# A change to a kernel

A Trainium2 kernel in raw Bass. Each change is traced through the code before it is run; then its result is given, and at the end why.

## The inputs

From the reference program:

~~~python
D_MODEL = 1024
BATCH = 1
SEQ = 256
DEPTH = 2
N_A_LAYERS = DEPTH // 2
N_B_LAYERS = DEPTH - N_A_LAYERS
A_HEADS = 16
A_HEAD_DIM = D_MODEL // A_HEADS
MOBA_BLOCK = 256
MOBA_TOPK = 3
MOBA_QCHUNK = 64
B_HEADS = 8
B_HEAD_DIM = D_MODEL // (2 * B_HEADS)
B_QBLOCK = 128
D_FF = 128 * (-(-8 * D_MODEL // (3 * 128)))
CONV_WIDTH = 3
ROPE_THETA = 500000.0
ROPE_FRACTION = 4
LN_EPS = 1e-5
SUBLN_EPS = 1e-5
DEEPNORM_ALPHA = (2 * DEPTH) ** 0.25
DEEPNORM_BETA = (8 * DEPTH) ** -0.25
kernel_name = "yoco_moba_diffattn_convffn_deepnorm"
_drawn_inputs = setup_inputs
def setup_inputs(seed: int = 0) -> dict:
    key = jax.random.key(seed)
    ks = jax.random.split(key, 16)
    D = D_MODEL
    f32 = jnp.float32
    nrm = lambda k, shape, s: jax.random.normal(k, shape, f32) * s
    x = jax.random.normal(ks[0], (BATCH, SEQ, D), f32)
    offsets = jax.random.randint(ks[1], (BATCH, 1), 0, 1024, dtype=jnp.int32)
    positions = offsets + jnp.arange(SEQ, dtype=jnp.int32)[None, :]
    qkv_scale = jnp.concatenate([jnp.ones((2 * D,), f32), jnp.full((D,), DEEPNORM_BETA, f32)])
    a_w_qkv = nrm(ks[2], (N_A_LAYERS, D, 3 * D), D ** -0.5) * qkv_scale
    a_w_o = nrm(ks[3], (N_A_LAYERS, D, D), D ** -0.5 * DEEPNORM_BETA)
    kv_scale = jnp.concatenate([jnp.ones((D,), f32), jnp.full((D,), DEEPNORM_BETA, f32)])
    w_kv_shared = nrm(ks[4], (D, 2 * D), D ** -0.5) * kv_scale
    b_w_q = nrm(ks[5], (N_B_LAYERS, D, D), D ** -0.5)
    b_w_o = nrm(ks[6], (N_B_LAYERS, D, D), D ** -0.5 * DEEPNORM_BETA)
    b_lambda = nrm(ks[7], (N_B_LAYERS, 4, B_HEAD_DIM), 0.1)
    b_subln_g = 1.0 + nrm(ks[8], (N_B_LAYERS, 2 * B_HEAD_DIM), 0.02)
    ln_g = 1.0 + nrm(ks[9], (DEPTH, 2, D), 0.02)
    ln_b = nrm(ks[10], (DEPTH, 2, D), 0.02)
    ffn_w_in = nrm(ks[11], (DEPTH, D, 2 * D_FF), D ** -0.5)
    ffn_conv_w = nrm(ks[12], (DEPTH, CONV_WIDTH, D_FF), CONV_WIDTH ** -0.5)
    ffn_conv_b = nrm(ks[13], (DEPTH, D_FF), 0.01)
    ffn_w_out = nrm(ks[14], (DEPTH, D_FF, D), D_FF ** -0.5 * DEEPNORM_BETA)
    return {"x": x, "positions": positions, "a_w_qkv": a_w_qkv, "a_w_o": a_w_o,
            "w_kv_shared": w_kv_shared, "b_w_q": b_w_q, "b_w_o": b_w_o,
            "b_lambda": b_lambda, "b_subln_g": b_subln_g, "ln_g": ln_g, "ln_b": ln_b,
            "ffn_w_in": ffn_w_in, "ffn_conv_w": ffn_conv_w, "ffn_conv_b": ffn_conv_b,
            "ffn_w_out": ffn_w_out}
def setup_inputs(seed=0):
    import zlib
    import numpy as np
    out = dict(_drawn_inputs(seed))
    spreads = {}
    factors = {'b_subln_g': 23.923, 'ffn_conv_b': 8.0}
    for name, (base, spread) in spreads.items():
        noise = np.random.default_rng([zlib.crc32(name.encode()), seed]).standard_normal(out[name].shape)
        drawn = base * np.exp(spread * noise) if base else spread * noise
        out[name] = __import__('jax').numpy.asarray(drawn.astype(out[name].dtype))
    for name, factor in factors.items():
        out[name] = (out[name] * factor).astype(out[name].dtype)
    return out
~~~

## The kernel

This version passes the check below. Parts that the changes do not touch are left out, as marked.

~~~python
import math
from contextlib import ExitStack
import concourse.bass as bass
import numpy as np
from concourse import mybir
F32 = mybir.dt.float32
F32R = mybir.dt.float32r
I32 = mybir.dt.int32
ALU = mybir.AluOpType
ACT = mybir.ActivationFunctionType
AX = mybir.AxisListType
# ... lines 12 to 17 stand in the diff
TWO_PI = 2.0 * math.pi
ROUND = 1.5 * 2.0 ** 23
def two_pi_pieces():
    rest, pieces = TWO_PI, []
# ... lines 22 to 27 left out
STEPS = {
# ... lines 29 to 39 left out
    "pv": ("PE", 0.7),
    "square": ("ACT", 0.7),
    "mean": ("DVE", 0.15),
    "subln": ("DVE", 0.5),
# ... lines 44 to 50 stand in the diff
TURN_FILLS = ("qkT", "probT", "outT")
HOP = 0.12
PATIENCE = {"split_hi": 4.0, "split_lo": 4.0, "drain": 1.0, "rope": 2.0}
def mixer_schedule(layer, first_chunk):
    A = layer == 0
    after = {}
# ... lines 57 to 67 stand in the diff
        c = chunk(*step[1:3]) if step[0] == "proj" else first_chunk + 12 + step[1] // 2
        uses[c] = step
    pair = lambda m: m // 2 if A else m
    for c in range(first_chunk + RING, first_chunk + 17):
        for half in range(2):
# ... lines 73 to 81 left out
    for cg in range(6):
        after[("drain", cg)] = [("proj", cg, 7, 1)]
        if cg + 2 < 6:
            after[("proj", cg + 2, 0, 0)].append(("drain", cg))
        if cg % 3 < 2:
            after[("rope", cg)] = [("drain", cg)]
            for f in range(2):
                after[("qkT", cg, f)] = [("rope", cg)]
# ... lines 90 to 96 stand in the diff
        add(("mask", m), ("scores", m), ("exp", m - 2))
        if m >= 2:
            after[("scores", m)].append(("mask", m - 2))
        add(("exp", m), ("mask", m), ("probT", m - 4 if A else m // 2 - 2))
        k = m if A else m // 2
        if A or m % 2:
# ... lines 103 to 105 left out
            add(("pv", k), ("probT_out", k), ("drain", 3 * g + 2), ("out_lo", pair(k) - 1) if A else ("subln", k - 1))
            if not A:
# ... lines 108 to 110 left out
                add(("outT", k), ("subln", k))
            if not A or m % 2:
                add(("out_hi", pair(k)), ("pv", k) if A else ("outT", k))
# ... lines 114 to 120 stand in the diff
    for kind, steps in kinds.items():
        if kind not in ("proj", "wo"):
            steps.sort()
    order = {"PE": [], "ACT": [], "DVE": []}
    free = dict.fromkeys(order, 0.0)
# ... lines 126 to 144 left out
        for kind, steps in waiting.items():
# ... lines 146 to 157 left out
        engine, takes = STEPS[step[0]]
# ... lines 159 to 161 left out
        free[engine] = end[step] = start + takes
# ... lines 163 to 165 left out
        elif step[0] in ("qkT_out", "probT_out") or not A and step[0] == "out_lo":
            turn_bank_free = end[step]
    return order
def yoco_trunk(nc, x, positions, a_w_qkv, a_w_o, w_kv_shared, b_w_q, b_w_o, b_lambda, b_subln_g,
               ln_g, ln_b, ffn_w_in, ffn_conv_w, ffn_conv_b, ffn_w_out, out):
    SEQ, D = x.shape[1], x.shape[2]
    LAYERS = ln_g.shape[0]
    DFF = ffn_w_out.shape[1]
    ST, KT = SEQ // P, D // P
    FT = DFF // P
    GROUPS = FT // 2
    HALF = D // 2
    ALPHA = (2 * LAYERS) ** 0.25
# ... lines 179 to 182 left out
    QKV_CHUNKS, WO_CHUNKS = 12, 4
    LAYER_CHUNKS = QKV_CHUNKS + WO_CHUNKS + 3 * GROUPS
    CHUNKS = LAYERS * LAYER_CHUNKS
    MAPS = 16
# ... lines 187 to 189 left out
    fill_of = {fill: n for n, fill in enumerate(fills)}
    def ffn_chunk(layer, i, which):
        base = layer * LAYER_CHUNKS + QKV_CHUNKS + WO_CHUNKS
# ... lines 193 to 198 stand in the diff
        def sem(name):
            return ctx.enter_context(nc.semaphore(name))
        raw = [sb(f"raw{s}", [P, CHUNK]) for s in range(RING)]
        w_hi = [sb(f"w_hi{s}", [P, CHUNK], F32R) for s in range(RING)]
        w_lo = [sb(f"w_lo{s}", [P, CHUNK], F32R) for s in range(RING)]
        xs = sb("xs", [P, ST, D])
# ... lines 205 to 210 stand in the diff
        oT_lo = sb("oT_lo", [P, KT, SEQ], F32R)
        masked = sb("masked", [P, 2, 3 * P])
        probs = sb("probs", [P, 4, 3 * P])
# ... lines 214 to 221 left out
        conv = sb("conv", [P, 2, SEQ])
        gelu = sb("gelu", [P, 2, SEQ])
        hidden = sb("hidden", [P, 2, SEQ])
        hT_hi = [sb(f"hT_hi{b}", [P, 2, SEQ], F32R) for b in range(2)]
        hT_lo = [sb(f"hT_lo{b}", [P, 2, SEQ], F32R) for b in range(2)]
# ... lines 227 to 230 left out
        stats = sb("stats", [P, ST, 2, 6])
# ... lines 232 to 235 left out
        ident = sb("ident", [P, P])
        causal = sb("causal", [P, 3 * P])
        zeros = sb("zeros", [P, 4 * P], F32R)
# ... lines 239 to 260 left out
        wide = [bank(f"wide{b}") for b in range(4)]
# ... lines 262 to 265 left out
        up_bank, gate_bank = side[0:2], side[2:4]
        raw_in = [sem(f"raw_in{s}") for s in range(RING)]
        hi_done, lo_done, chunk_used = sem("hi_done"), sem("lo_done"), sem("chunk_used")
# ... lines 269 to 271 left out
        angle_done, sines_done, lam_dot_done, lam_exp_done = (
            sem("angle_done"), sem("sines_done"), sem("lam_dot_done"), sem("lam_exp_done"))
        pool_step, act_step, dve_step = sem("pool_step"), sem("act_step"), sem("dve_step")
        xT_filled, xhi_done, xlo_done = sem("xT_filled"), sem("xhi_done"), sem("xlo_done")
        cols_filled, cols_drained = sem("cols_filled"), sem("cols_drained")
        proj_drained, rope_done = sem("proj_drained"), sem("rope_done")
        turn_filled, turn_drained = sem("turn_filled"), sem("turn_drained")
        scores_done, max_done, exp_done, norm_done = (
            sem("scores_done"), sem("max_done"), sem("exp_done"), sem("norm_done"))
# ... lines 281 to 288 stand in the diff
        @block.sync
        def _(sp):
            def load_x(st):
                sp.dma_start(xs[:, st, :], x[0, st * P:(st + 1) * P, :]).then_inc(x_in[st], 16)
            load_x(0)
            def load(c, slot, dst, src):
                if not isinstance(c, int) or c >= RING:
                    sp.wait_ge(lo_done, c - RING + 1)
                sp.dma_start(dst(raw[slot][:, :]), src).then_inc(raw_in[slot], 16)
            for layer in range(LAYERS):
                base = layer * LAYER_CHUNKS
                for cg in range(6):
                    g, mat = divmod(cg, 3)
                    if layer == 0:
                        w, col = a_w_qkv[0], mat * D + g * HALF
                    else:
# ... lines 305 to 313 stand in the diff
                    c = base + QKV_CHUNKS + t
                    load(c, c % RING, lambda r: r.rearrange("p (k n) -> p k n", k=2),
                         wo[2 * P * t:2 * P * (t + 1), :].rearrange("(k p) n -> p k n", p=P))
# ... lines 317 to 339 left out
        def _(pool):
# ... lines 341 to 367 left out
            for n in range(2 * LAYERS):
                if n % 2 == 0:
                    if n:
                        pool.wait_ge(norm_x_done, 4 * n)
# ... lines 372 to 374 left out
                if n == 2:
                    for p in range(MAPS // 2):
                        pool.wait_ge(mean_sq_done, p + 1)
# ... lines 378 to 383 stand in the diff
        @block.scalar
        def _(act):
            def split_hi(c, slot, round_of, parts=(slice(0, CHUNK),), last=True):
                act.wait_ge(raw_in[slot], round_of)
                if not isinstance(c, int) or c >= RING:
                    act.wait_ge(chunk_used, c - RING + 1)
                for part in parts:
                    ins = nc.scalar.activation(w_hi[slot][:, part], raw[slot][:, part], ACT.Copy)
                if last:
                    ins.then_inc(hi_done, 1)
            def split_static(c, half=None):
                part = slice(0, CHUNK) if half is None else slice(half * CHUNK // 2, (half + 1) * CHUNK // 2)
                if c < CHUNKS:
                    split_hi(c, c % RING, 16 * (c // RING + 1), (part,), half != 0)
            def xT_hi_part(n, fills=range(4)):
                for f in fills:
                    act.wait_ge(xT_filled, 4 * n + f + 1)
                    st, half = divmod(f, 2)
# ... lines 402 to 412 stand in the diff
            act.wait_ge(lam_dot_done, 1)
            nc.scalar.activation(lam_exp[:, :], lam_dot[:, :], ACT.Exp).then_inc(lam_exp_done, 1)
            for layer in range(LAYERS):
                base = layer * LAYER_CHUNKS
                for kind, m, *rest in schedule[layer]["ACT"]:
# ... lines 418 to 467 left out
                    elif kind == "out_hi" and layer == 0:
                        act.wait_ge(pv_done, 2 * m + 2)
                        nc.scalar.activation(oT_hi[:, m, :], out_bank[:, 0:SEQ], ACT.Copy).then_inc(ohi_done, 1)
                    elif kind == "out_hi":
# ... lines 472 to 497 stand in the diff
                    for tt in range(2):
                        act.wait_ge(conv_done, 2 * t + tt + 1)
# ... lines 500 to 520 stand in the diff
                    xT_hi_part(2 * layer + 2, (0, 1))
                    split_static(base + LAYER_CHUNKS + 1)
                    split_static(base + LAYER_CHUNKS + 2)
                    xT_hi_part(2 * layer + 2, (2, 3))
        @block.vector
        def _(dve):
            steps = {"n": 0, "i": None, "from": 0, "per": 0}
            def link(ins):
                steps["n"] += 1
                ins.then_inc(dve_step, 1)
# ... lines 531 to 537 stand in the diff
                                              ALU.subtract)
                if last:
                    ins.then_inc(lo_done, 1)
            def split_static(c, half=None):
                part = slice(0, CHUNK) if half is None else slice(half * CHUNK // 2, (half + 1) * CHUNK // 2)
                if c < CHUNKS:
                    split_lo(c, c % RING, part, half != 0)
            def xT_lo_part(n, fills):
                for f in fills:
                    dve.wait_ge(xhi_done, 4 * n + f + 1)
                    st, half = divmod(f, 2)
                    part = (slice(None), slice(4 * half, 4 * half + 4), slice(st * P, (st + 1) * P))
# ... lines 550 to 569 stand in the diff
                if st == 0:
                    dve.wait_ge(norm_in, 32 * (n // 2 + 1))
                for half in range(2):
                    cols = slice(half * HALF, (half + 1) * HALF)
                    last = nc.vector.scalar_tensor_tensor(xs[:, st, cols], xs[:, st, cols], moments[:, st, 0:1],
                                                          gain[:, n % 2, cols], ALU.subtract, ALU.mult)
                link(last)
                dve.wait_ge(std_done, ST * n + st + 1)
                for half in range(2):
# ... lines 579 to 589 stand in the diff
            for st in range(ST):
                last = nc.vector.tensor_scalar(angle[:, st, :], freq[:, :], pos_f[:, st:st + 1], None, ALU.mult)
            link(last)
# ... lines 593 to 626 left out
            for layer in range(LAYERS):
                base = layer * LAYER_CHUNKS
                for kind, m, *rest in schedule[layer]["DVE"]:
# ... lines 630 to 692 left out
                    elif kind == "out_lo":
                        dve.wait_ge(ohi_done, 8 * layer + m + 1)
                        if layer == 0:
                            nc.vector.tensor_tensor(oT_lo[:, m, :], out_bank[:, 0:SEQ], oT_hi[:, m, :].bitcast(F32),
                                                    ALU.subtract).then_inc(olo_done, 1)
                        else:
                            nc.vector.scalar_tensor_tensor(oT_lo[:, m, :], turn_bank[:, 0:SEQ], sub_gain[:, 0:1],
                                                           oT_hi[:, m, :].bitcast(F32), ALU.mult,
                                                           ALU.subtract).then_inc(turn_drained, 1)
# ... lines 702 to 742 stand in the diff
                        dve.wait_ge(hhi_done, 2 * t + tt + 1)
                        nc.vector.tensor_tensor(hT_lo[b][:, tt, :], hidden[:, tt, :], hT_hi[b][:, tt, :].bitcast(F32),
# ... lines 745 to 760 stand in the diff
                if layer + 1 < LAYERS:
                    xT_lo_part(2 * layer + 2, (0, 1))
                    split_static(base + LAYER_CHUNKS + 1)
# ... lines 764 to 770 left out
        def _(pe):
            def product(dst, a_hi, a_lo, b_hi, b_lo, start, stop):
                nc.tensor.matmul(dst, a_hi, b_hi, start=start, stop=False, skip_group_check=True)
                nc.tensor.matmul(dst, a_hi, b_lo, start=False, stop=False, skip_group_check=True)
                return nc.tensor.matmul(dst, a_lo, b_hi, start=False, stop=stop, skip_group_check=True)
            def x_transposes(n, fills=range(4)):
                for f in fills:
                    st, half = divmod(f, 2)
                    if n == 0:
                        pe.wait_ge(x_in[st], 16)
                        pe.wait_ge(consts_done, 1)
                    else:
                        pe.wait_ge(norm_x_done, 4 * (n - 1) + f + 1)
                    for k in range(4):
# ... lines 785 to 791 stand in the diff
                    j = MAPS * layer + m
# ... lines 793 to 803 stand in the diff
                        cols = slice((kt % 4) * HALF, (kt % 4 + 1) * HALF)
                        rs = slice(st * P, (st + 1) * P)
                        last = product(wide[2 * (cg % 2) + st][:, :], xT_hi[:, kt, rs], xT_lo[:, kt, rs],
                                       w_hi[c % RING][:, cols], w_lo[c % RING][:, cols], kt == 0, kt == KT - 1)
                        if kt % 4 == 3 and st == 1:
                            last.then_inc(chunk_used, 1)
                    elif kind == "qkT":
                        cg, f = m, rest[0]
# ... lines 812 to 877 left out
                    elif kind == "outT":
                        pe.wait_ge(head_done, m + 1)
                        pe.wait_ge(turn_drained, fill_of[(1, "outT", m)])
                        for st in range(ST):
# ... lines 882 to 890 stand in the diff
                                pe.wait_ge(turn_drained, fill_of[(1, "outT", kt)] + 1)
                            if kt % 2 == 0:
                                pe.wait_ge(lo_done, c + 1)
# ... lines 894 to 912 stand in the diff
                        for kt in range(KT):
                            cols = slice(kt * 2 * P + tt * P, kt * 2 * P + (tt + 1) * P)
# ... lines 915 to 955 stand in the diff
    from concourse import bacc
    from concourse.bass_utils import run_bass_kernel_spmd
    nc = bacc.Bacc("TRN2", target_bir_lowering=False, num_devices=1)
    arrays, args = {}, []
    for name in _INS:
        a = np.ascontiguousarray(inputs[name])
        arrays[f"in_{name}"] = a
        args.append(nc.dram_tensor(f"in_{name}", a.shape, mybir.dt.from_np(a.dtype), kind="ExternalInput").ap())
    shape = inputs["x"].shape
    args.append(nc.dram_tensor("out_0", shape, F32, kind="ExternalOutput").ap())
# ... lines 966 to 968 left out
~~~

## The check

Each version is built for the chip and then run in the instruction-level simulator with its race detector on. The run must end, and the outputs must be finite and agree with the reference within bounds. A version can fail by a data race, a semaphore race, a deadlock, NaN or inf, wrong values, a read of memory that it has not written, or a refusal by the build. The simulator fills memory that was never written with NaN and refuses most reads of bytes that still belong to an earlier tile. The race detector takes semaphore waits and drains, with what follows from them, as order. Queue order serves between TensorE's matmuls and transposes, except in the row-tile case below; on another engine it does not order a compute instruction's write after an earlier compute instruction's read, whatever the distance. It also counts as data races, when nothing orders them, two engines on one PSUM bank and 32-partition quadrant, reads included; two matmuls from different row tiles of one tiling mode into one bank and quadrant; and two Pool instructions in which different Q7 cores both read or both write the same 16 partitions, the cores being counted from each operand's start partition. A wait on an engine's compute instruction covers its earlier compute instructions. Most reads of SBUF or PSUM bytes last written under another tensor's name are refused, padding included.

## Change 1, to the kernel above

~~~diff
--- before.py
+++ after.py
@@ -12,6 +12,8 @@
 P = 128
 RING = 3
 CHUNK = 2048
+FIRST = 3
+PIECES = 4
 MASKED = -1e30
 SUM_EPS = 1e-5
 ROPE_THETA = 500000.0
@@ -44,7 +46,7 @@
     "outT": ("PE", 0.2),
     "out_hi": ("ACT", 0.3),
     "out_lo": ("DVE", 0.4),
-    "wo": ("PE", 1.3),
+    "wo": ("PE", 0.65),
     "split_hi": ("ACT", 0.96),
     "split_lo": ("DVE", 1.15),
 }
@@ -57,11 +59,14 @@
     def add(step, *needs):
         after[step] = [n for n in needs if n in after]
     chunk = lambda cg, kt: first_chunk + 2 * cg + kt // 4
-    products = [("proj", 0, kt, 0) for kt in range(8)] + [("proj", 1, kt, 0) for kt in range(4)]
-    products += [("proj", 0, kt, 1) for kt in range(8)] + [("proj", 1, kt, 1) for kt in range(4)]
+    ahead = [] if A else [("proj", 1, kt, 0) for kt in range(4)]
+    products = [("proj", 0, kt, 0) for kt in range(8)] + ahead + [("proj", 0, kt, 1) for kt in range(8)]
+    products += [("proj", 1, kt, st) for kt in range(4) for st in range(2) if ("proj", 1, kt, st) not in ahead]
     products += [("proj", cg, kt, st) for cg in range(1, 6) for kt in range(4 if cg == 1 else 0, 8) for st in range(2)]
-    products += [("wo", kt, st) for kt in range(4) for st in range(2)]
-    products += [("wo", kt, st) for st in range(2) for kt in range(4, 8)]
+    products += [("wo", kt, st, half) for kt in range(4) for st in range(2) for half in range(2)]
+    products += [("wo", kt, 0, half) for half in range(2) for kt in range(4, 8)]
+    products += [("wo", kt, 1, half) for kt in range(4, 6) for half in range(2)]
+    products += [("wo", kt, 1, half) for half in range(2) for kt in range(6, 8)]
     previous = None
     uses = {}
     for step in products:
@@ -90,7 +95,7 @@
                 after[("qkT_out", cg, f)] = [("qkT", cg, f)]
             if cg >= 3:
                 after[("drain", cg)].append(("qkT", cg - 3, 1))
-    after[("wo", 0, 0)].append(("drain", 5))
+    after[("wo", 0, 0, 0)].append(("drain", 5))
     for m in range(16):
         g, f = m // 8, m // 4 % 2
         after[("scores", m)] = [("qkT_out", 3 * g, f), ("qkT_out", 3 * g + 1, f)]
@@ -114,7 +119,8 @@
                 add(("out_lo", pair(k)), ("out_hi", pair(k)))
     for kt in range(8):
         for st in range(2):
-            after[("wo", kt, st)].append(("out_lo", kt))
+            for half in range(2):
+                after[("wo", kt, st, half)].append(("out_lo", kt))
     kinds = {}
     for step in after:
         kinds.setdefault(step[0], []).append(step)
@@ -193,6 +199,10 @@
         if which == 2:
             return base + 3 * i + 2 if isinstance(i, int) and i == GROUPS - 1 else base + 3 * i + 4
         return base + 3 * i - 1 + which if not isinstance(i, int) or i > 0 else base + which
+    def up_of(first, tt):
+        return wide[2][:, tt * SEQ:(tt + 1) * SEQ] if first else up_bank[tt][:, 0:SEQ]
+    def gate_of(first, tt):
+        return wide[3][:, tt * SEQ:(tt + 1) * SEQ] if first else gate_bank[tt][:, 0:SEQ]
     with ExitStack() as ctx:
         def sb(name, shape, dt=F32):
             return ctx.enter_context(nc.sbuf_tensor(name, shape, dt))
@@ -205,6 +215,7 @@
         xT_hi = sb("xT_hi", [P, KT, SEQ], F32R)
         xT_lo = sb("xT_lo", [P, KT, SEQ], F32R)
         rows = [sb("q_rows", [P, ST, HALF]), sb("k_rows", [P, ST, HALF])]
+        token_rows = rows[0]
         headT = [sb("qT", [P, KT, SEQ]), sb("kT", [P, KT, SEQ])]
         v_rows = sb("v_rows", [P, ST, D])
         oT_hi = sb("oT_hi", [P, KT, SEQ], F32R)
@@ -281,8 +292,12 @@
         pv_done, squares_done, eps_done, mean_sq_done, rms_done, head_done = (
             sem("pv_done"), sem("squares_done"), sem("eps_done"), sem("mean_sq_done"), sem("rms_done"), sem("head_done"))
         ohi_done, olo_done = sem("ohi_done"), sem("olo_done")
-        y0_done, var_done, std_done, norm_x_done = sem("y0_done"), sem("var_done"), sem("std_done"), sem("norm_x_done")
+        y_done, var_done, std_done, norm_x_done = sem("y_done"), sem("var_done"), sem("std_done"), sem("norm_x_done")
         up0_done, gate0_done = sem("up0_done"), sem("gate0_done")
+        first_in = [sem(f"first_in{c}") for c in range(FIRST)]
+        hi_pieces, lo_pieces = sem("hi_pieces"), sem("lo_pieces")
+        tokens_done, tokens_out, first_up_done, first_gate_done = (
+            sem("tokens_done"), sem("tokens_out"), sem("first_up_done"), sem("first_gate_done"))
         tap_done, conv_done, gelu_done, hidden_done = sem("tap_done"), sem("conv_done"), sem("gelu_done"), sem("hidden_done")
         hhi_done, hlo_done = sem("hhi_done"), sem("hlo_done")
         block = ctx.enter_context(nc.Block())
@@ -305,9 +320,15 @@
                         w, col = (b_w_q[0], g * HALF) if mat == 0 else (w_kv_shared, (mat - 1) * D + g * HALF)
                     for h in range(2):
                         c = base + 2 * cg + h
-                        load(c, c % RING, lambda r: r.rearrange("p (k n) -> p k n", k=4),
-                             w[4 * P * h:4 * P * (h + 1), col:col + HALF].rearrange("(k p) n -> p k n", p=P))
-                        if c == 0:
+                        src = w[4 * P * h:4 * P * (h + 1), col:col + HALF].rearrange("(k p) n -> p k n", p=P)
+                        if c < FIRST:
+                            sp.dma_start(raw[c][:, 0:CHUNK // 2].rearrange("p (k n) -> p k n", k=2),
+                                         src[:, 0:2, :]).then_inc(first_in[c], 16)
+                            sp.dma_start(raw[c][:, CHUNK // 2:CHUNK].rearrange("p (k n) -> p k n", k=2),
+                                         src[:, 2:4, :]).then_inc(raw_in[c], 16)
+                        else:
+                            load(c, c % RING, lambda r: r.rearrange("p (k n) -> p k n", k=4), src)
+                        if c == 1:
                             load_x(1)
                 wo = (a_w_o if layer == 0 else b_w_o)[0]
                 for t in range(WO_CHUNKS):
@@ -378,6 +399,14 @@
                         nc.gpsimd.tensor_tensor(rms_inv[:, p % 2, :], mean_sq[:, p % 2, :], minus_half[:, :],
                                                 ALU.pow).then_inc(rms_done, 1)
                 for st in range(ST):
+                    if n % 2 == 0 and st == 1:
+                        c = (n // 2) * LAYER_CHUNKS + QKV_CHUNKS + WO_CHUNKS + 1
+                        pool.wait_ge(hi_done, c + 1)
+                        pool.wait_ge(lo_done, c)
+                        for part in (slice(0, CHUNK // 2), slice(CHUNK // 2, CHUNK)):
+                            last = nc.gpsimd.tensor_tensor(w_lo[c % RING][:, part], raw[c % RING][:, part],
+                                                           w_hi[c % RING][:, part].bitcast(F32), ALU.subtract)
+                        last.then_inc(lo_done, 1)
                     pool.wait_ge(var_done, ST * n + st + 1)
                     nc.gpsimd.tensor_tensor(std_inv[:, st:st + 1], var_eps[:, st:st + 1], minus_half[:, 0:1],
                                             ALU.pow).then_inc(std_done, 1)
@@ -402,11 +431,19 @@
                     nc.scalar.activation(xT_hi[:, 4 * half:4 * half + 4, st * P:(st + 1) * P],
                                          side[f][:, :].rearrange("p (k q) -> p k q", k=4),
                                          ACT.Copy).then_inc(xhi_done, 1)
-            xT_hi_part(0, (0, 1))
-            split_static(0)
+            def first_piece(c, q):
+                act.wait_ge(*((first_in[c], 16) if q < PIECES // 2 else (raw_in[c], 16)))
+                part = slice(q * CHUNK // PIECES, (q + 1) * CHUNK // PIECES)
+                nc.scalar.activation(w_hi[c][:, part], raw[c][:, part], ACT.Copy).then_inc(
+                    hi_pieces if q < PIECES - 1 else hi_done, 1)
+            for fill in range(2):
+                xT_hi_part(0, (fill,))
+                first_piece(0, fill)
+            for c, q in ((0, 2), (0, 3), (1, 0), (1, 1), (1, 2), (1, 3)):
+                first_piece(c, q)
             xT_hi_part(0, (2, 3))
-            split_static(1)
-            split_static(2)
+            for q in range(PIECES):
+                first_piece(2, q)
             act.wait_ge(angle_done, 1)
             nc.scalar.activation(sines[:, 0], angle[:, :, :], ACT.Sin)
             nc.scalar.activation(sines[:, 1], angle[:, :, :], ACT.Sin, scale=0.5).then_inc(sines_done, 1)
@@ -472,26 +509,37 @@
                         act.wait_ge(turn_filled, fill_of[(1, "outT", m)] + 1)
                         nc.scalar.activation(oT_hi[:, m, :], turn_bank[:, 0:SEQ], ACT.Copy,
                                              scale=sub_gain[:, 0:1]).then_inc(ohi_done, 1)
-                xT_hi_part(2 * layer + 1)
-                split_static(base + QKV_CHUNKS + WO_CHUNKS + 1)
-                split_static(base + QKV_CHUNKS + WO_CHUNKS + 2)
+                c = base + QKV_CHUNKS + WO_CHUNKS
+                split_static(c + 1, 0)
+                xT_hi_part(2 * layer + 1, (0, 1))
+                split_static(c + 1, 1)
+                split_static(c + 2)
+                xT_hi_part(2 * layer + 1, (2, 3))
                 def ffn_group(i, peeled):
                     t = GROUPS * layer + i
                     cu, cg = ffn_chunk(layer, i, 0), ffn_chunk(layer, i, 1)
-                    at = 1 if peeled == "loop" else i
+                    at = 2 if peeled == "loop" else i
+                    first = peeled == "first"
                     slot_u, slot_g = ffn_chunk(layer, at, 0) % RING, ffn_chunk(layer, at, 1) % RING
                     def split_after(c, slot):
                         if peeled == "loop":
-                            first = ffn_chunk(layer, 1, 0) + {slot_u: 0, slot_g: 1}.get(slot, 2) + RING
-                            split_hi(c + RING, slot, 16 * (first // RING + 1) + 16 * (i - 1))
+                            loop_first = ffn_chunk(layer, 2, 0) + {slot_u: 0, slot_g: 1}.get(slot, 2) + RING
+                            split_hi(c + RING, slot, 16 * (loop_first // RING + 1) + 16 * (i - 2))
                         else:
                             split_static(c + RING)
+                    if first:
+                        for st in range(ST):
+                            act.wait_ge(*((tokens_done, layer + 1) if st == 0 else (chunk_used, cg + 1)))
+                            nc.scalar.activation(token_rows[:, st, :], wide[st][:, :], ACT.Copy).then_inc(tokens_out, 1)
+                            split_after((cu, cg)[st], (slot_u, slot_g)[st])
                     for tt in range(2):
-                        if tt == 0:
-                            act.wait_ge(up0_done, t + 1)
+                        if first:
+                            act.wait_ge(first_up_done, layer + 1)
+                        elif tt == 0:
+                            act.wait_ge(up0_done, t - layer)
                         else:
                             act.wait_ge(chunk_used, cu + 1)
-                        nc.scalar.activation(conv[:, tt, :], up_bank[tt][:, 0:SEQ], ACT.Identity,
+                        nc.scalar.activation(conv[:, tt, :], up_of(first, tt), ACT.Identity,
                                              scale=conv_cols[:, layer, bass.ds(2 * FT + 2 * i + tt, 1)],
                                              bias=conv_cols[:, layer, bass.ds(3 * FT + 2 * i + tt, 1)]
                                              ).then_inc(tap_done, 1)
@@ -500,21 +548,23 @@
                         if peeled == "loop" or t > 0:
                             act.wait_ge(hidden_done, 2 * t + tt - 1)
                         nc.scalar.activation(gelu[:, tt, :], conv[:, tt, :], ACT.Gelu_apprx_tanh).then_inc(gelu_done, 1)
-                    split_after(cu, slot_u)
-                    if peeled != "last":
-                        split_after(cg, slot_g)
+                    if not first:
+                        split_after(cu, slot_u)
+                        if peeled != "last":
+                            split_after(cg, slot_g)
                     into = hT_hi[1 if peeled == "last" else 0]
                     for tt in range(2):
                         act.wait_ge(hidden_done, 2 * t + tt + 1)
-                        if tt == 0 and peeled == "loop":
+                        if tt == 0 and peeled in ("second", "loop"):
                             act.wait_ge(chunk_used, cg + 2)
                         nc.scalar.activation(into[:, tt, :], hidden[:, tt, :], ACT.Copy).then_inc(hhi_done, 1)
                     if peeled == "last":
                         split_after(cg, slot_g)
-                    if peeled == "loop":
+                    if peeled in ("second", "loop"):
                         split_after(cg + 1, (slot_g + 1) % RING)
                 ffn_group(0, "first")
-                with act.Fori(1, GROUPS - 1) as i:
+                ffn_group(1, "second")
+                with act.Fori(2, GROUPS - 1) as i:
                     ffn_group(i, "loop")
                 ffn_group(GROUPS - 1, "last")
                 if layer + 1 < LAYERS:
@@ -531,7 +581,7 @@
                 if steps["i"] is None:
                     dve.wait_ge(dve_step, steps["n"])
                 else:
-                    dve.wait_ge(dve_step, steps["n"] + (steps["i"] - 1) * steps["per"])
+                    dve.wait_ge(dve_step, steps["n"] + (steps["i"] - 2) * steps["per"])
             def split_lo(c, slot, part=slice(0, CHUNK), last=True):
                 dve.wait_ge(hi_done, c + 1)
                 ins = nc.vector.tensor_tensor(w_lo[slot][:, part], raw[slot][:, part], w_hi[slot][:, part].bitcast(F32),
@@ -550,20 +600,19 @@
                     nc.vector.tensor_tensor(xT_lo[part], side[f][:, :].rearrange("p (k q) -> p k q", k=4),
                                             xT_hi[part].bitcast(F32), ALU.subtract).then_inc(xlo_done, 1)
             def residual(n, st):
-                if st == 0:
-                    dve.wait_ge(y0_done, n + 1)
-                else:
-                    dve.wait_ge(chunk_used, (n // 2) * LAYER_CHUNKS + (QKV_CHUNKS + WO_CHUNKS if n % 2 == 0
-                                                                       else LAYER_CHUNKS))
                 for half in range(2):
                     part = xs[:, st, half * HALF:(half + 1) * HALF]
-                    last = nc.vector.scalar_tensor_tensor(part, part, ALPHA, wide[2 * st + half][:, :],
-                                                          ALU.mult, ALU.add)
+                    if (st, half) == (1, 1):
+                        dve.wait_ge(chunk_used, (n // 2) * LAYER_CHUNKS + (QKV_CHUNKS + WO_CHUNKS if n % 2 == 0
+                                                                           else LAYER_CHUNKS))
+                    else:
+                        dve.wait_ge(y_done, 3 * n + 2 * st + half + 1)
+                    link(nc.vector.scalar_tensor_tensor(part, part, ALPHA, wide[2 * st + half][:, :], ALU.mult, ALU.add))
+                    last = nc.vector.bn_stats(stats[:, st, half, :], part)
+                    if half == 0 and st == 1 and n % 2 == 0:
+                        xT_lo_part(n + 1, (0, 1))
                 link(last)
             def layer_norm(n, st):
-                for half in range(2):
-                    last = nc.vector.bn_stats(stats[:, st, half, :], xs[:, st, half * HALF:(half + 1) * HALF])
-                link(last)
                 link(nc.vector.bn_aggr(moments[:, st, :], stats[:, st, :, :].rearrange("p a b -> p (a b)")))
                 nc.vector.tensor_scalar(var_eps[:, st:st + 1], moments[:, st, 1:2], SUM_EPS, None,
                                         ALU.add).then_inc(var_done, 1)
@@ -579,11 +628,19 @@
                     cols = slice(half * HALF, (half + 1) * HALF)
                     nc.vector.scalar_tensor_tensor(xs[:, st, cols], xs[:, st, cols], std_inv[:, st:st + 1],
                                                    shift[:, n % 2, cols], ALU.mult, ALU.add).then_inc(norm_x_done, 1)
-            xT_lo_part(0, (0, 1))
-            split_static(0)
+            def first_piece(c, q):
+                dve.wait_ge(*((hi_pieces, (PIECES - 1) * c + q + 1) if q < PIECES - 1 else (hi_done, c + 1)))
+                part = slice(q * CHUNK // PIECES, (q + 1) * CHUNK // PIECES)
+                nc.vector.tensor_tensor(w_lo[c][:, part], raw[c][:, part], w_hi[c][:, part].bitcast(F32),
+                                        ALU.subtract).then_inc(lo_pieces if q < PIECES - 1 else lo_done, 1)
+            for fill in range(2):
+                xT_lo_part(0, (fill,))
+                first_piece(0, fill)
+            for c, q in ((0, 2), (0, 3), (1, 0), (1, 1), (1, 2), (1, 3)):
+                first_piece(c, q)
             xT_lo_part(0, (2, 3))
-            split_static(1)
-            split_static(2)
+            for q in range(PIECES):
+                first_piece(2, q)
             dve.wait_ge(small_in, 16 * 8)
             dve.wait_ge(consts_done, 1 + ROT)
             link(nc.vector.tensor_copy(pos_f[:, :], pos_i[:, :]))
@@ -702,41 +759,48 @@
                 residual(2 * layer, 0)
                 layer_norm(2 * layer, 0)
                 residual(2 * layer, 1)
-                xT_lo_part(2 * layer + 1, (0, 1))
                 layer_norm(2 * layer, 1)
                 xT_lo_part(2 * layer + 1, (2, 3))
-                split_static(base + QKV_CHUNKS + WO_CHUNKS + 1)
+                dve.wait_ge(lo_done, base + QKV_CHUNKS + WO_CHUNKS + 2)
                 split_static(base + QKV_CHUNKS + WO_CHUNKS + 2)
                 def ffn_group(i, peeled):
                     t = GROUPS * layer + i
                     cu, cg = ffn_chunk(layer, i, 0), ffn_chunk(layer, i, 1)
-                    at = 1 if peeled == "loop" else i
+                    at = 2 if peeled == "loop" else i
+                    first = peeled == "first"
                     slot_u, slot_g = ffn_chunk(layer, at, 0) % RING, ffn_chunk(layer, at, 1) % RING
                     def split_after(c, slot):
                         if peeled == "loop":
                             split_lo(c + RING, slot)
                         else:
                             split_static(c + RING)
+                    if first:
+                        split_after(cu, slot_u)
+                        split_after(cg, slot_g)
                     for tt in range(2):
+                        up = up_of(first, tt)
                         dve.wait_ge(tap_done, 2 * t + tt + 1)
-                        link(nc.vector.scalar_tensor_tensor(conv[:, tt, 1:SEQ], up_bank[tt][:, 0:SEQ - 1],
+                        link(nc.vector.scalar_tensor_tensor(conv[:, tt, 1:SEQ], up[:, 0:SEQ - 1],
                                                             conv_cols[:, layer, bass.ds(FT + 2 * i + tt, 1)],
                                                             conv[:, tt, 1:SEQ], ALU.mult, ALU.add))
-                        nc.vector.scalar_tensor_tensor(conv[:, tt, 2:SEQ], up_bank[tt][:, 0:SEQ - 2],
+                        nc.vector.scalar_tensor_tensor(conv[:, tt, 2:SEQ], up[:, 0:SEQ - 2],
                                                        conv_cols[:, layer, bass.ds(2 * i + tt, 1)],
                                                        conv[:, tt, 2:SEQ], ALU.mult, ALU.add).then_inc(conv_done, 1)
-                    split_after(cu, slot_u)
+                    if not first:
+                        split_after(cu, slot_u)
                     for tt in range(2):
                         dve.wait_ge(gelu_done, 2 * t + tt + 1)
-                        if tt == 0:
-                            dve.wait_ge(gate0_done, t + 1)
+                        if first:
+                            dve.wait_ge(first_gate_done, layer + 1)
+                        elif tt == 0:
+                            dve.wait_ge(gate0_done, t - layer)
                         else:
                             dve.wait_ge(chunk_used, cg + 1)
                         if peeled == "loop" or t > 0:
                             dve.wait_ge(hhi_done, 2 * t + tt - 1)
-                        nc.vector.tensor_tensor(hidden[:, tt, :], gelu[:, tt, :], gate_bank[tt][:, 0:SEQ],
+                        nc.vector.tensor_tensor(hidden[:, tt, :], gelu[:, tt, :], gate_of(first, tt),
                                                 ALU.mult).then_inc(hidden_done, 1)
-                    if peeled != "last":
+                    if peeled in ("second", "loop"):
                         split_after(cg, slot_g)
                     b = 1 if peeled == "last" else 0
                     for tt in range(2):
@@ -745,16 +809,17 @@
                                                 ALU.subtract).then_inc(hlo_done, 1)
                     if peeled == "last":
                         split_after(cg, slot_g)
-                    if peeled == "loop":
+                    if peeled in ("second", "loop"):
                         split_after(cg + 1, (slot_g + 1) % RING)
                 ffn_group(0, "first")
+                ffn_group(1, "second")
                 before = steps["n"]
                 LINKS = 2
-                with dve.Fori(1, GROUPS - 1) as i:
+                with dve.Fori(2, GROUPS - 1) as i:
                     steps["i"], steps["per"] = i, LINKS
                     ffn_group(i, "loop")
                 assert steps["n"] == before + LINKS
-                steps["n"], steps["i"] = before + LINKS * (GROUPS - 2), None
+                steps["n"], steps["i"] = before + LINKS * (GROUPS - 3), None
                 ffn_group(GROUPS - 1, "last")
                 residual(2 * layer + 1, 0)
                 layer_norm(2 * layer + 1, 0)
@@ -785,7 +850,7 @@
                         last = nc.tensor.transpose(side[f][:, k * P:(k + 1) * P],
                                                    xs[:, st, (4 * half + k) * P:(4 * half + k + 1) * P], ident[:, :])
                     last.then_inc(xT_filled, 1)
-            x_transposes(0)
+            x_transposes(0, (0, 1))
             for layer in range(LAYERS):
                 base = layer * LAYER_CHUNKS
                 for kind, m, *rest in schedule[layer]["PE"]:
@@ -793,11 +858,15 @@
                     if kind == "proj":
                         cg, (kt, st) = m, rest
                         c = base + 2 * cg + kt // 4
+                        if cg == 0 and layer and kt == 0:
+                            x_transposes(2 * layer, (2 * st, 2 * st + 1))
+                        if layer == 0 and (cg, kt, st) == (0, 6, 0):
+                            x_transposes(0, (2, 3))
                         if cg == 0 and kt % 4 == 0:
-                            if layer and kt == 0:
-                                x_transposes(2 * layer, (2 * st, 2 * st + 1))
                             pe.wait_ge(xlo_done, 8 * layer + 2 * st + kt // 4 + 1)
-                        if kt % 4 == 0:
+                        if c < FIRST and kt % 4 < PIECES - 1:
+                            pe.wait_ge(lo_pieces, (PIECES - 1) * c + kt % 4 + 1)
+                        elif c < FIRST or kt % 4 == 0:
                             pe.wait_ge(lo_done, c + 1)
                         if kt == 0 and st == 0 and cg >= 2:
                             pe.wait_ge(proj_drained, 12 * layer + 2 * cg - 2)
@@ -882,9 +951,11 @@
                             last = nc.tensor.transpose(turn_bank[:, st * P:(st + 1) * P], head_out[:, st, :], ident[:, :])
                         last.then_inc(turn_filled, 1)
                     elif kind == "wo":
-                        kt, st = m, rest[0]
+                        kt, (st, half) = m, rest
                         c = base + QKV_CHUNKS + kt // 2
-                        if st == 0:
+                        if (kt, st, half) == (6, 1, 1):
+                            x_transposes(2 * layer + 1, (0, 1))
+                        if st == 0 and half == 0:
                             if layer == 0:
                                 pe.wait_ge(olo_done, kt + 1)
                             else:
@@ -894,19 +965,32 @@
                             if kt == 0:
                                 pe.wait_ge(proj_drained, 12 * layer + 12)
                         rs = slice(st * P, (st + 1) * P)
-                        for half in range(2):
-                            cols = slice((2 * (kt % 2) + half) * HALF, (2 * (kt % 2) + half + 1) * HALF)
-                            last = product(wide[2 * st + half][:, :], oT_hi[:, kt, rs], oT_lo[:, kt, rs],
-                                           w_hi[c % RING][:, cols], w_lo[c % RING][:, cols], kt == 0, kt == KT - 1)
-                        if st == 1 and kt % 2 == 1:
+                        cols = slice((2 * (kt % 2) + half) * HALF, (2 * (kt % 2) + half + 1) * HALF)
+                        last = product(wide[2 * st + half][:, :], oT_hi[:, kt, rs], oT_lo[:, kt, rs],
+                                       w_hi[c % RING][:, cols], w_lo[c % RING][:, cols], kt == 0, kt == KT - 1)
+                        if st == 1 and half == 1 and kt % 2 == 1:
                             last.then_inc(chunk_used, 1)
                         elif kt == KT - 1:
-                            last.then_inc(y0_done, 1)
-                x_transposes(2 * layer + 1)
-                for b in range(4):
-                    nc.tensor.matmul(wide[b][:, :], zeros[:, 0:P], zeros[:, :], start=True, stop=True)
-                pe.wait_ge(xlo_done, 8 * layer + 8)
-                def features(banks, slot, free, done0):
+                            last.then_inc(y_done, 1)
+                cu, cg = ffn_chunk(layer, 0, 0), ffn_chunk(layer, 0, 1)
+                for st in range(ST):
+                    if st == 1:
+                        x_transposes(2 * layer + 1, (2, 3))
+                    for n, c in enumerate((cu, cg)):
+                        if st == 0:
+                            pe.wait_ge(lo_done, c + 1)
+                        for kt in range(KT):
+                            if n == 0 and kt % 4 == 0:
+                                pe.wait_ge(xlo_done, 8 * layer + 4 + 2 * st + kt // 4 + 1)
+                            rs = slice(st * P, (st + 1) * P)
+                            cols = slice(kt * 2 * P, (kt + 1) * 2 * P)
+                            last = product(wide[st][:, n * 2 * P:(n + 1) * 2 * P], xT_hi[:, kt, rs], xT_lo[:, kt, rs],
+                                           w_hi[c % RING][:, cols], w_lo[c % RING][:, cols], kt == 0, kt == KT - 1)
+                        if st == 1:
+                            last.then_inc(chunk_used, 1)
+                        elif n == 1:
+                            last.then_inc(tokens_done, 1)
+                def features(banks, slot, free, done0, between=None):
                     for tt in range(2):
                         if free is not None:
                             pe.wait_ge(*free[tt])
@@ -915,41 +999,66 @@
                             last = product(banks[tt][:, 0:SEQ], w_hi[slot][:, cols], w_lo[slot][:, cols],
                                            xT_hi[:, kt, :], xT_lo[:, kt, :], kt == 0, kt == KT - 1)
                         last.then_inc(done0 if tt == 0 else chunk_used, 1)
-                def second_product(i, slot, sts, final=False):
-                    if 0 in sts:
-                        pe.wait_ge(lo_done, ffn_chunk(layer, i, 2) + 1)
-                        pe.wait_ge(hlo_done, 2 * (GROUPS * layer + i) + 2)
-                    b = 1 if final else 0
-                    for st in sts:
-                        rs = slice(st * P, (st + 1) * P)
+                        if tt == 0 and between:
+                            between()
+                def first_group_transposes():
+                    pe.wait_ge(tokens_out, ST * (layer + 1))
+                    for dst, done, col in ((wide[2], first_up_done, 0), (wide[3], first_gate_done, 2 * P)):
                         for tt in range(2):
-                            for half in range(2):
-                                cols = slice((2 * tt + half) * HALF, (2 * tt + half + 1) * HALF)
-                                last = product(wide[2 * st + half][:, :], hT_hi[b][:, tt, rs], hT_lo[b][:, tt, rs],
-                                               w_hi[slot][:, cols], w_lo[slot][:, cols], False, final and tt == 1)
-                        if st == 1:
-                            last.then_inc(chunk_used, 1)
-                        elif final:
-                            last.then_inc(y0_done, 1)
+                            for st in range(ST):
+                                last = nc.tensor.transpose(dst[:, tt * SEQ + st * P:tt * SEQ + (st + 1) * P],
+                                                           token_rows[:, st, col + tt * P:col + (tt + 1) * P], ident[:, :])
+                        last.then_inc(done, 1)
+                def zero_y():
+                    pe.wait_ge(conv_done, 2 * GROUPS * layer + 2)
+                    pe.wait_ge(hidden_done, 2 * GROUPS * layer + 2)
+                    for b in range(4):
+                        nc.tensor.matmul(wide[b][:, :], zeros[:, 0:P], zeros[:, :], start=True, stop=True)
+                def second_product(slot, b, st, half, stop=False):
+                    rs = slice(st * P, (st + 1) * P)
+                    for tt in range(2):
+                        cols = slice((2 * tt + half) * HALF, (2 * tt + half + 1) * HALF)
+                        last = product(wide[2 * st + half][:, :], hT_hi[b][:, tt, rs], hT_lo[b][:, tt, rs],
+                                       w_hi[slot][:, cols], w_lo[slot][:, cols], False, stop and tt == 1)
+                    return last
+                def second_ready(i):
+                    pe.wait_ge(lo_done, ffn_chunk(layer, i, 2) + 1)
+                    pe.wait_ge(hlo_done, 2 * (GROUPS * layer + i) + 2)
                 def ffn_group(i, peeled):
                     t = GROUPS * layer + i
-                    at = 1 if peeled == "loop" else i
-                    first = peeled == "first"
+                    at = 2 if peeled == "loop" else i
+                    second = peeled == "second"
+                    slot_g = ffn_chunk(layer, at, 1) % RING
                     pe.wait_ge(lo_done, ffn_chunk(layer, i, 0) + 1)
                     features(up_bank, ffn_chunk(layer, at, 0) % RING,
-                             None if first else [(conv_done, 2 * t - 1), (conv_done, 2 * t)], up0_done)
+                             None if second else [(conv_done, 2 * t - 1), (conv_done, 2 * t)], up0_done,
+                             first_group_transposes if second else None)
                     pe.wait_ge(lo_done, ffn_chunk(layer, i, 1) + 1)
-                    features(gate_bank, ffn_chunk(layer, at, 1) % RING,
-                             None if first else [(hidden_done, 2 * t - 1), (hidden_done, 2 * t)], gate0_done)
-                    if peeled == "loop":
-                        second_product(i - 1, (ffn_chunk(layer, at, 1) + 1) % RING, range(ST))
-                ffn_group(0, "first")
-                with pe.Fori(1, GROUPS - 1) as i:
+                    features(gate_bank, slot_g,
+                             None if second else [(hidden_done, 2 * t - 1), (hidden_done, 2 * t)], gate0_done)
+                    if second:
+                        zero_y()
+                    if peeled != "last":
+                        second_ready(i - 1)
+                        for st in range(ST):
+                            for half in range(2):
+                                last = second_product((slot_g + 1) % RING, 0, st, half)
+                        last.then_inc(chunk_used, 1)
+                ffn_group(1, "second")
+                with pe.Fori(2, GROUPS - 1) as i:
                     ffn_group(i, "loop")
                 ffn_group(GROUPS - 1, "last")
                 for st in range(ST):
-                    for i in (GROUPS - 2, GROUPS - 1):
-                        second_product(i, ffn_chunk(layer, i, 2) % RING, (st,), i == GROUPS - 1)
+                    for half in range(2):
+                        for i in (GROUPS - 2, GROUPS - 1):
+                            if (st, half) == (0, 0):
+                                second_ready(i)
+                            final = i == GROUPS - 1
+                            last = second_product(ffn_chunk(layer, i, 2) % RING, final, st, half, final)
+                            if (st, half) == (1, 1):
+                                last.then_inc(chunk_used, 1)
+                            elif final:
+                                last.then_inc(y_done, 1)
 _INS = ["x", "positions", "a_w_qkv", "a_w_o", "w_kv_shared", "b_w_q", "b_w_o", "b_lambda", "b_subln_g", "ln_g",
         "ln_b", "ffn_w_in", "ffn_conv_w", "ffn_conv_b", "ffn_w_out"]
 def kernel(**inputs):
~~~

### Trace

1. The hunks in order.
   - Constants: `FIRST = 3`, `PIECES = 4`; the "wo" step cost is halved.
   - Schedule: projection order changes; "wo" steps gain a `half`, for kt 4 to 7 ordered st 0 first, then st 1.
   - `up_of`/`gate_of`: the first FFN group uses halves of `wide[2]`/`wide[3]` in place of `up_bank`/`gate_bank`. `token_rows` is `rows[0]`.
   - Semaphores: `y_done`, `first_in`, `hi_pieces`, `lo_pieces`, `tokens_done`, `tokens_out`, `first_up_done`, `first_gate_done`.
   - Sync: chunks 0 to 2 load as two DMAs each.
   - Pool: splits one chunk per layer into `w_lo` and increments `lo_done`.
   - ACT: pieced first splits, token copies, second group peeled too, loop from 2.
   - DVE: residual per half with `bn_stats`, pieced splits, loop from 2.
   - PE: moved transposes, token-major first group, transposes into `wide[2]` and `wide[3]`, `zero_y`, second product per half.

2. Constants. D_FF = 128·22 = 2816, so FT = 22, GROUPS = 11 and LAYER_CHUNKS = 16 + 33 = 49. Layer 0 FFN chunks: group 0 has 16, 17; group 1 has 18, 19; down 0 is 20; group 2 has 21, 22; down 1 is 23; the last group has 45, 46, with downs 47 and 48.

3. First loads. Does a piece read raw data too early? Pieces 0 and 1 wait `first_in[c]` 16, pieces 2 and 3 wait `raw_in[c]` 16; each DMA moves 1024 columns. Chunk 3 later brings `raw_in[0]` to 32, which is what `16 * (c // RING + 1)` asks. DVE waits `hi_pieces` 3c+q+1 for q < 3 and `hi_done` c+1 for q = 3; PE waits the same form on `lo_pieces`. One kt is 512 columns, one piece. The counts agree.

4. Startup order. PE transposes fills 0 and 1, does (0,kt,0) for kt 0 to 5, then fills 2 and 3, then kt 6 and 7. ACT and DVE do the pieces of chunks 0 and 1 before fills 2 and 3. With `ahead` empty in layer 0, chunk 2 is used only after st 1 of cg 0. No cycle arises.

5. `lo_done` now has two incrementers, DVE and Pool. Can increments mix? In layer 0, Pool has c = 17, waits `hi_done` 18 and `lo_done` 17, then brings it to 18. DVE waits `dve.wait_ge(lo_done, base + QKV_CHUNKS + WO_CHUNKS + 2)`, 18, before splitting chunk 18. Each increment is ordered by a wait. For Pool's write to `w_lo[2]`, ACT's split of 17 waited `chunk_used` 15, and Pool waits for that split. SP's load of 20 waits `lo_done` 18.

6. PE's transposes before (6,1,1) wait `norm_x_done` 1 and 2. DVE reaches these through `y_done` 1, 2 and Pool's `std_done` for st 0, which precedes Pool's split. `residual(0,1)` half 0 waits `y_done` 3, incremented at (7,1,0), which is earlier on PE. Its `xT_lo_part` needs those transposes and ACT's copies; ACT first splits half of chunk 17, needing `chunk_used` 15, reached at (5,1,1). Half 1 waits `chunk_used` 16, at (7,1,1). This completes. Some `side` aliases are in left-out lines and are not guessed at.

7. Residual statistics. `link` waits after each in-place update before `bn_stats`, and the final `link(last)` covers both `bn_stats` before `bn_aggr`. The in-place norm writes come after that wait. In the loop LINKS stays 2; the trips are i = 2 to 9, eight, matching `GROUPS - 3`.

8. PE's first group, st 0, writes `wide[0]`, st 1 `wide[1]`. DVE's residual reads precede `xlo_done` 5. The two accumulation groups in a bank run one after the other, so the second start clears bits only after the first sum is complete; data stay, as the Trainium skill states on PSUM. ACT copies `wide[0]` at `tokens_done` while PE fills `wide[1]`, another bank. It copies `wide[1]` after `chunk_used` 18.

9. Transposes into `wide[2]` and `wide[3]` wait `tokens_out` 2. Before them PE had waited `xlo_done` 8, which follows DVE's last residual reads. Columns `tt * SEQ + st * P` match `up_of`. `token_rows` is written in full by ACT before this read. PE filling `wide[3]` while ACT reads `wide[2]` touches different banks.

10. Readers of `wide[2]`. `up_of(first, tt)` gives `wide[2][:, tt * SEQ:(tt + 1) * SEQ]`: tt 0 is bytes 0 to 1023 and tt 1 bytes 1024 to 2047 per partition of one 2 KiB bank. Formerly `up_bank[tt]` was a separate bank per tt. Do ACT and DVE meet there?
    - ACT, group 0: for tt 0 it waits `first_up_done` 1, reads `wide[2][:, 0:256]` and increments `tap_done` to 1. For tt 1 it waits only `first_up_done` 1 again, already met, and reads `wide[2][:, 256:512]`.
    - DVE: `dve.wait_ge(tap_done, 2 * t + tt + 1)` is `tap_done` 1 for tt 0, then it reads `up[:, 0:SEQ - 1]`, columns 0 to 254, and later 0 to 253.

11. Is there an order between ACT's tt 1 read and DVE's tt 0 reads? ACT's wait on `conv_done` stands in the following tt loop, after both taps, so it holds back the gelu and not the second tap. DVE's tt 0 wait needs only the first tap. Neither side waits for the other. All 128 partitions are used, so all four quadrants of one bank are shared. The Trainium skill states that ScalarE reads with VectorE reads on one bank × quadrant raise the collision even at disjoint columns, and the check counts it.

12. Could the timing keep them apart? ACT's second tap follows its first directly, and DVE is released by that first tap. No order covers the pair whatever the spacing, and the actual intervals probably overlap. The same pair recurs in layer 1.

13. Remaining places. In the first FFN group `wide[3]` is read by DVE alone. `zero_y` waits `conv_done` 2 and `hidden_done` 2 before overwriting, and `tokens_out` covers `wide[0]` and `wide[1]`. `up0_done` at t − layer: layer 1, i = 1 gives 11, after ten increments of layer 0, which agrees. Final products increment `y_done` at (0,0), (0,1), (1,0), giving 4 to 6 for n = 1, and `chunk_used` twice at (1,1). ACT's group 1 write to `hT_hi[0]` waits `chunk_used` 21, the use of chunk 20.

14. Weighing. Waits and counts close elsewhere, and values would come out right by the dataflow. The unordered pair in the first FFN group, ACT's second tap against DVE's first tap reads of bank `wide[2]`, exists on every schedule. The forecast is a PSUM bank conflict reported as a data race in layer 0.

Verdict before the run: it fails with a data race (chance of passing: 5 in 100).

### Result

The version failed with a data race.

~~~text
PsumBankConflict: PSUM bank conflict (core 0): DVE READ(wide2) and the earlier Activation READ(wide2) both use PSUM bank 2, partitions 0-31, and nothing orders them: the earlier instruction is Activation instruction #138 and engine DVE is only synchronized with Activation instructions through #137.
Prior Instruction I-618 : ACT Activation wait:S[first_up_done]>=1 out=[dt.float32@conv_set+256:[[512, 128], [1, 256]]] in=[dt.float32@wide2_set+256:[[512, 128], [1, 256]], dt.float32@conv_cols_set+67:[[176, 128], [1, 1]], dt.float32@conv_cols_set+45:[[176, 128], [1, 1]], 0] func=ActivationFunctionType.Identity  update:S[tap_done]++1
Current Instruction I-1590 : DVE TensorScalarPtr wait:S[tap_done]>=1 out=[dt.float32@conv_set+1:[[512, 128], [1, 255]]] in=[dt.float32@wide2_set:[[512, 128], [1, 255]], dt.float32@conv_cols_set+22:[[176, 128], [1, 1]], dt.float32@conv_set+1:[[512, 128], [1, 255]]] op0=AluOpType.mult reverse0=False op1=AluOpType.add reverse1=False apply_transpose=False is_tensor_scalar_addr=False is_scalar_tensor_tensor=True is_tensor_tensor_scan=False negate_second_output=False  update:S[dve_step]++1
~~~

## Trying a fix

Steps 10 and 11 found it: ACT I-618 reads `wide2` from column 256, while DVE I-1590, released by `tap_done` 1, reads the same bank. DVE has to wait for both first-group taps; waiting there leaves ACT and the later groups unchanged.

~~~diff
--- before.py
+++ after.py
@@ -780,5 +780,5 @@
                     for tt in range(2):
                         up = up_of(first, tt)
-                        dve.wait_ge(tap_done, 2 * t + tt + 1)
+                        dve.wait_ge(tap_done, 2 * t + (2 if first else tt + 1))
                         link(nc.vector.scalar_tensor_tensor(conv[:, tt, 1:SEQ], up[:, 0:SEQ - 1],
                                                             conv_cols[:, layer, bass.ds(FT + 2 * i + tt, 1)],
~~~

With `first`, DVE now waits `tap_done` 2 in layer 0 and 24 in layer 1, so both ACT reads of `wide[2]` come before any DVE read there. ACT issues both taps before its first `conv_done` wait, so no cycle arises, and later groups keep their counts. The remaining risk is a second fault in the left-out lines, such as the bank aliases or the loads, which the stop in layer 0 may have hidden. Chance of passing: 86 in 100.

The patched version passed the check.

The run confirms that waiting for both taps ends the conflict in both layers; the patched version was not run on a chip. The patch cures the fault: DVE's reads of the bank now follow all of ACT's. It gives up the overlap of DVE's first-`tt` convolution with ACT's second tap, and keeps the whole change. The printed code shows no second place to mend. The forecast's left-out lines were named as a risk, and the cause rests on none.

## Why change 1 failed

The deciding rule is a PSUM conflict per bank and 32-partition quadrant, reads included; the check's text and the Trainium skill's PSUM page agree on it. In the kernel before the change, `up_bank[tt]` gave each `tt` its own bank, so a wait for one tap was enough.

A chip would be exposed too: the skill reports mostly wrong data for readers that collide in this way. This kernel was not run on a chip.

The trace in hindsight. The forecast of the trace was right. Steps 10 and 11 decided it: they name the pair in the message and the missing order between its two reads.

The counts hold on recounting: `lo_done` 17 then 18 around Pool's split, `y_done` 4 to 6 for n = 1, eight loop trips, and `up0_done` 11 after ten increments.

Step 12's "probably overlap" is a guess, which the verdict does not need. Step 8's "DVE's residual reads precede `xlo_done` 5" holds for `wide[0]` and `wide[1]`, the banks that the step is about; the residual's read of `wide[3]` comes after that increment, and the wait for `xlo_done` 8 in step 9 covers it. Step 6 leaves the `side` aliases open, since they are in left-out lines. The patched version keeps the pieced loads, Pool's split and the moved transposes, so those doubts are settled for the simulator only. The trace names no second fault, and the patched version showed none.

To carry over. When per-tile PSUM operands that had separate banks are packed into one bank, check each pair of accesses by two different engines among TensorE, ScalarE and VectorE in one 32-partition quadrant, for different tiles too and reads included: a semaphore that orders one tile's reads does not cover the next tile's read of the same bank.
